# A change to a kernel

A Trainium2 kernel in Tile. Each change is traced through the code before it is run; then its result is given, and at the end why.

## The inputs

From the reference program:

~~~python
D_MODEL = 1024
BATCH = 1
SEQ = 256
DEPTH = 1
D_MIX = 1024
FOX_HEADS = 6
FOX_HEAD_DIM = 64
FOX_WIDTH = FOX_HEADS * FOX_HEAD_DIM
Q_BLOCK = 128
GLA_HEADS = 4
GLA_DV = 96
GLA_DK = 48
GLA_KWIDTH = GLA_HEADS * GLA_DK
GLA_VWIDTH = GLA_HEADS * GLA_DV
GLA_GATE_RANK = 16
GLA_GATE_TAU = 16.0
GLA_CHUNK = 64
POOL_WINDOWS = (2, 4, 8, 16)
POOL_GROUP = 64
POOL_WIDTH = len(POOL_WINDOWS) * POOL_GROUP
IN_SPLITS = (FOX_WIDTH, FOX_WIDTH, FOX_WIDTH, FOX_HEADS,
             GLA_KWIDTH, GLA_KWIDTH, GLA_VWIDTH, GLA_VWIDTH, GLA_GATE_RANK,
             POOL_WIDTH)
IN_OFFSETS = tuple(int(o) for o in np.cumsum(IN_SPLITS)[:-1])
N_IN = sum(IN_SPLITS)
FORGET_OFFSET = 3 * FOX_WIDTH
N_EXPERTS = 32
TOP_K = 4
D_EXPERT = 1024
SWIGLU_ALPHA = 1.702
SWIGLU_LIMIT = 7.0
MOE_BLOCK = 256
N_MOD = 6
LN_EPS = 1e-5
RMS_EPS = 1e-6
DEEPNORM_ALPHA = (2 * DEPTH) ** 0.25
DEEPNORM_BETA = (8 * DEPTH) ** -0.25
kernel_name = 'hybrid_fox_gla_pool_moe_deepnorm'
~~~

The reference program's inputs, by name, type and shape:

~~~text
x: float32 [1, 256, 1024]
c: float32 [1, 1024]
w_ada: float32 [1, 1024, 6144]
b_ada: float32 [1, 6144]
w_in: float32 [1, 1024, 2582]
b_in: float32 [1, 2582]
gla_w_a2: float32 [1, 16, 192]
gla_b_a: float32 [1, 192]
gla_norm_g: float32 [1, 384]
pool_w: float32 [1, 4, 64, 64]
pool_scale: float32 [1, 256]
w_out: float32 [1, 1024, 1024]
ln1_g: float32 [1, 1024]
ln1_b: float32 [1, 1024]
w_router: float32 [1, 1024, 32]
b_router: float32 [1, 32]
w_gate_up: float32 [1, 32, 1024, 2048]
b_gate_up: float32 [1, 32, 2048]
w_down: float32 [1, 32, 1024, 1024]
b_down: float32 [1, 32, 1024]
ln2_g: float32 [1, 1024]
ln2_b: float32 [1, 1024]
~~~

## The kernel

This version passes the check below. Parts that the changes do not touch are left out, as marked.

~~~python
from contextlib import ExitStack
import numpy as np
import concourse.bass as bass
import concourse.tile as tile
from concourse import mybir
from concourse._compat import with_exitstack
F32 = mybir.dt.float32
BF16 = mybir.dt.bfloat16
I32 = mybir.dt.int32
U32 = mybir.dt.uint32
AF = mybir.ActivationFunctionType
OP = mybir.AluOpType
AX = mybir.AxisListType
PSUM = bass.MemoryType.PSUM
P = 128
D = 1024
KT = D // P
S = 256
TT = S // P
NE = 32
TOPK = 4
# ... lines 22 to 29 stand in the diff
RANK = 16
TAU = 16.0
CH = 64
WINS = (2, 4, 8, 16)
PG = 64
# ... lines 35 to 37 left out
LN_EPS = 1e-5
RMS_EPS = 1e-6
NEG = -1e30
# ... lines 41 to 49 stand in the diff
R_ZB, R_BA, R_NG, R_G1, R_G2, R_L1G, R_L1B, R_L2G, R_L2B, R_END = 0, 4, 5, 6, 8, 10, 12, 14, 16, 18
def shape_constants():
    k = np.zeros((P, K_END), np.float32)
    i = np.arange(P)
    a, b = i[:, None], i[None, :]
    same = (a // CH) == (b // CH)
    k[:, K_ID:K_ID + P] = a == b
    k[:, K_TRIC:K_TRIC + P] = same & (a <= b)
    k[:, K_AFTC:K_AFTC + P] = same & (a > b)
    k[:, K_TRII:K_TRII + P] = a <= b
    k[:, K_TRII + P:K_TRII + 2 * P] = 1.0
    k[:, K_TRIS:K_TRIS + P] = a < b
    k[:, K_MASK + P:K_MASK + 2 * P] = np.where(b <= a, 0.0, NEG)
    k[:, K_IOTA:K_IOTA + CAP] = 1.0 + np.arange(CAP)
    k[:, K_E32:K_E32 + NE] = np.arange(NE)
    k[:, K_E4:K_E4 + P] = i[:, None] % 32 == 0
    k[:, K_I4:K_I4 + NE] = i[:, None] % 32 == np.arange(NE)
    s = np.arange(S)
    for w, win in enumerate(WINS):
        band = ((s[None, :] - a >= 0) & (s[None, :] - a < win)) / np.minimum(s + 1, win)[None, :]
        band = band - (s[None, :] == a)
        late = ((b - a >= 0) & (b - a < win)) / float(win) - (a == b)
# ... lines 72 to 81 stand in the diff
    rings = [ctx.enter_context(tc.tile_pool(name="ring", bufs=NA))]
    turn = [0]
    def ring_tile(name):
        i = 0
        if len(rings) > 1:
            i = int(turn[0] % (NA + NB) >= NA)
            turn[0] += 1
# ... lines 89 to 101 stand in the diff
    trii = kc[:, K_TRII:K_TRII + 2 * P]
    ones = kc[:, K_TRII + P:K_TRII + 2 * P]
    iota1 = kc[:, K_IOTA:K_IOTA + CAP]
# ... lines 105 to 111 stand in the diff
    gat = const.tile([P, TT, NE], F32, name="gat")
# ... lines 113 to 130 stand in the diff
        t = pool.tile([P, 8], F32, tag="rsq", name=name)
        V.tensor_scalar(t[:, :n], var, scale, eps, op0=OP.mult, op1=OP.add)
        G.tensor_tensor(o, t[:, :n], half[:, :n], op=OP.pow)
# ... lines 134 to 139 left out
    with tc.tile_pool(name="early", bufs=1) as ea, tc.tile_pool(name="late", bufs=1, side="right") as la_, \
            tc.tile_pool(name="pps", bufs=8, space=PSUM) as pps:
        def bank(name):
            return pps.tile([P, 512], F32, tag="b", name=name)
        ada, wz1 = [], []
        def load_ada1(cc):
            t = ring_tile(f"ada1_{cc}").rearrange("p (k s n) -> p k s n", k=KT, s=2)
            for h in range(2):
                SY.dma_start(t[:, :, h], w_ada[0, :, h * D + cc * 256:h * D + (cc + 1) * 256]
                             .rearrange("(k p) n -> p k n", p=P))
            ada.append(t.rearrange("p k s n -> p k (s n)"))
# ... lines 151 to 189 stand in the diff
                t = ring_tile(f"{nm}_{i}").rearrange("p (k n) -> p k n", n=D)
                SY.dma_start(t, w_ada[0, i * 512:(i + 1) * 512, j * D:(j + 1) * D].rearrange("(k p) n -> p k n", p=P))
# ... lines 192 to 210 stand in the diff
        V.tensor_mul(cond, cond, colv[:, 56:64])
        hT = la_.tile([P, KT, S], F32, tag="hT", name="hT")
        for q in range(4):
            b = bank(f"xT{q}").rearrange("p (k s) -> p k s", k=2)
            for kk in range(2):
# ... lines 216 to 221 left out
        zb = ea.tile([P, ZN + GKW + GVW], F32, name="zb")
        for r, c0, n in ((R_ZB, 0, 512), (R_ZB + 1, 512, 512), (R_ZB + 2, 1024, 512), (R_ZB + 3, 1536, ZN - 1536),
                         (R_BA, ZN, GKW), (R_NG, ZN + GKW, GVW)):
            b = bank(f"zb{r}")
            add_row(b[:, :n], r, n, True)
            A.copy(zb[:, c0:c0 + n], b[:, :n])
# ... lines 228 to 234 stand in the diff
                for k in range(KT):
                    g = slice(32 * (k // 2), 32 * (k // 2) + 32)
                    mm(b[g], cond[:, k:k + 1].to_broadcast([P, 32]), ada[cc][:, k], k % 2 == 0, k % 2 == 1)
                A.copy(part, b)
# ... lines 239 to 243 left out
            for q in range(4):
                mm(b[:, q // 2, q % 2], part[:, q * P:(q + 1) * P], kc[:, K_E4:K_E4 + P] if cc == 0 else ones, True, True)
            V.tensor_add(m1[:, :, 2 * cc:2 * cc + 2], b[:, :, :, 0],
                         colv[:, 0:16].rearrange("p (s k) -> p s k", s=2)[:, :, 2 * cc:2 * cc + 2])
            k = 2 * cc
# ... lines 249 to 275 stand in the diff
        G.memset(kz, 0.0)
        for m in range(6):
            for h2 in range(2):
                r = slice(64 * h2, 64 * h2 + 64)
                bias = colv[r, 48 + m:49 + m]
                src = pqk[m // 2][r, m % 2]
# ... lines 282 to 297 left out
        neg = ea.tile([P, TT, FH + GKW], F32, tag="tmp", name="neg")
        V.tensor_scalar(neg, lin, 0.0, None, op0=OP.min)
        V.scalar_tensor_tensor(lab, neg, 2.0, lin, op0=OP.mult, op1=OP.subtract)
        A.activation(lab, lab, AF.Exp)
        A.activation(lab, lab, AF.Ln, bias=1.0)
        V.tensor_sub(lab, neg, lab)
        ls = lab[:, :, 0:FH]
        la = lin[:, :, FH:]
# ... lines 306 to 313 left out
        for h in range(FH):
            r = 64 * (1 - h % 2)
            SY.dma_start(kz[r:r + 1, h], FT[h:h + 1])
        b = bank("pFq")
        mm(b[:, 0:FH], trii[:, :P], ls[:, 0], True, True)
        mm(b[:, FH:2 * FH], ones, ls[:, 0], True, False)
# ... lines 320 to 343 stand in the diff
        for a in range(2):
            b = bank(f"pq{a}")
            for j in range(2):
                r = slice(64 * j, 64 * j + 64)
                mm(b[r, :S], pw[r, a], pm[r, a], True, True)
            V.tensor_scalar(oT[:, 6 + a], b[:, :S], colv[:, 54 + a:55 + a], None, op0=OP.mult)
        ss = [ea.tile([P, FH, P], F32, tag="s0", name="sc0"), ea.tile([P, FH, S], F32, tag="s1", name="sc1")]
        for t in range(TT):
            n = (t + 1) * P
            s = ss[t]
            for h in range(FH):
                b = bank(f"ps{t}_{h}")
                mm(b[:, :n], qz[:, h, t * P:(t + 1) * P], kz[:, h, :n], True, True)
                V.scalar_tensor_tensor(s[:, h], b[:, :n], Fq[:, t * FH + h:t * FH + h + 1],
                                       kc[:, K_MASK + S - n:K_MASK + S], op0=OP.add, op1=OP.add)
            mx = ea.tile([P, FH], F32, tag="mx", name=f"mx{t}")
            V.tensor_reduce(mx, s, axis=AX.X, op=OP.max, negate=True)
            sm = ea.tile([P, FH], F32, tag="sm", name=f"sm{t}")
            for h in range(FH):
# ... lines 363 to 368 stand in the diff
                h = 2 * m + h2
                b = bank(f"ppT{h}")
                T.transpose(b[:, 0:P], ss[0][:, h], ident)
                for k in range(2):
                    T.transpose(b[:, (1 + k) * P:(2 + k) * P], ss[1][:, h, k * P:(k + 1) * P], ident)
                pT = ea.tile([P, 384], F32, tag=f"pT{h2}", name=f"pT{h}")
                A.copy(pT, b[:, :384])
                r = slice(64 * h2, 64 * h2 + 64)
                hd = slice(h * FD, (h + 1) * FD)
# ... lines 378 to 425 stand in the diff
            for n in range(3):
                t, r0 = n // 2, (n % 2) * CH
                b = bank(f"kv{a}{n}")
                mm(b[:, :192], kout[r0:r0 + CH, t, 2 * a:2 * a + 2, :].rearrange("p h d -> p (h d)"),
# ... lines 430 to 437 left out
        for t in range(TT):
            b = bank(f"at{t}").rearrange("p (h n) -> p h n", h=GH)
            at = la_.tile([P, GH, P], F32, tag=("eb", "kin")[t], name=f"at{t}")
# ... lines 441 to 455 left out
            ms = la_.tile([P, GH], F32, tag="ms", name=f"ms{t}")
            V.tensor_reduce(ms, sq.rearrange("p (h d) -> p h d", h=GH), axis=AX.X, op=OP.add)
            rs = la_.tile([P, GH], F32, tag="rsg", name=f"rsg{t}")
            rsqrt(rs, ms, 1.0 / GV, RMS_EPS, GH, la_, f"rtg{t}")
# ... lines 460 to 482 stand in the diff
            part = la_.tile([P, 512], F32, tag="part", name=f"row{j}")
            A.copy(part, b)
            b = bank(f"pcol{j}").rearrange("p (q m) -> p q m", q=4)
            for q in range(4):
                T.transpose(b[:, q], part[:, q * P:(q + 1) * P], ident)
            V.tensor_add(m2[:, j].rearrange("p (n q) -> p n q", n=2), b[:, :, 0:P:64].rearrange("p q n -> p n q"),
                         colv[:, 24 + 8 * j:32 + 8 * j].rearrange("p (n q) -> p n q", n=2))
        V.tensor_mul(hA, m2[:, 1], colv[:, 64:72])
        V.tensor_mul(hB, m2[:, 1], colv[:, 72:80])
        V.tensor_add(hB, hB, m2[:, 0])
# ... lines 493 to 499 stand in the diff
            for j in range(3):
                T.transpose(b[:, j], o_gla[:, t, j * P:(j + 1) * P], ident)
            A.copy(oT[:, 3:6, t * P:(t + 1) * P], b[:, 0:3])
        h2T = la_.tile([P, KT, S], F32, tag="hT", name="h2T")
        lgp = la_.tile([P, S], F32, name="lgp")
        lg = la_.tile([P, TT, NE], F32, name="lg")
        top = la_.tile([P, TT, 8], F32, name="top")
        tix = la_.tile([P, TT, 8], U32, name="tix")
        txf = la_.tile([P, TT, 8], F32, name="txf")
        ntop = la_.tile([P, TT], F32, name="ntop")
# ... lines 510 to 515 stand in the diff
                for k in (3, 4, 5):
                    mm(py[t][n], oT[:, k, t * P:(t + 1) * P], wo[k // 4][:, k % 4, n * 512:(n + 1) * 512], False, k == 5)
                y = xs[:, t, n * 512:(n + 1) * 512]
                V.scalar_tensor_tensor(y, y, ALPHA, py[t][n], op0=OP.mult, op1=OP.add)
# ... lines 520 to 525 left out
            for q in range(2):
# ... lines 527 to 530 left out
                for j in range(4):
                    k = 4 * q + j
                    o = h2T[:, k, t * P:(t + 1) * P]
                    if j % 2:
                        A.activation(o, b[:, j], AF.Identity, bias=hB[:, k:k + 1], scale=hA[:, k:k + 1])
                    else:
                        V.tensor_scalar(o, b[:, j], hA[:, k:k + 1], hB[:, k:k + 1], op0=OP.mult, op1=OP.add)
            b = bank(f"plg{t}")
# ... lines 539 to 577 stand in the diff
    wk = ctx.enter_context(tc.tile_pool(name="wk", bufs=2, side="right", reuse_waits="tile"))
    one = ctx.enter_context(tc.tile_pool(name="one", bufs=1, side="right", reuse_waits="tile"))
    g2p = one.tile([P, D], F32, name="g2p")
    bgu = one.tile([P, 512], F32, name="bgu")
    bdn = one.tile([NE, D], F32, tag="row", name="bdn")
# ... lines 583 to 603 left out
    def load_next():
        kind, e, f, a = jobs[done[0]]
        loaded.setdefault((kind, e), []).extend(f(*a))
        done[0] += 1
    def weights(kind, e):
        while len(loaded.get((kind, e), ())) < KT:
            load_next()
# ... lines 611 to 639 stand in the diff
            for kind in range(2):
                w = None if k == KT else up(k, kind)
                for hf in range(2):
                    o = gu[hf * 64:(hf + 1) * 64, kind]
# ... lines 644 to 653 left out
        A.activation(s, g, AF.Sigmoid, scale=SW_ALPHA)
        V.scalar_tensor_tensor(l, l, 1.0, g, op0=OP.add, op1=OP.mult)
        V.tensor_mul(l, l, s)
        return l
    def down(act, m, dn, yb, nm):
# ... lines 659 to 664 left out
        for f in range(KT):
            w = dn(f)
            for n in range(2):
                mm(b[n * 64:(n + 1) * 64], aT[:, f % 4, (f // 4) * 64:(f // 4) * 64 + 64],
                   w[:, n * 512:(n + 1) * 512], f == 0, f == KT - 1)
# ... lines 670 to 679 stand in the diff
            with tc.For_i(0, NE, 1) as e:
                n_e = nc.values_load(cnti[0:1, bass.ds(e, 1)], min_val=0, max_val=S)
                for pair in range(2):
                    with tc.If(n_e > CAP * (1 + 2 * pair)):
                        nm = f"x{pair}"
                        pc2 = one.tile([P, TT, 2], F32, tag="pc2", name=f"pc2{nm}")
                        gc2 = one.tile([P, TT, 2], F32, tag="gc2", name=f"gc2{nm}")
                        oh4 = one.tile([P, 4], F32, tag="oh4", name=f"oh4{nm}")
                        V.tensor_copy(oh4, ident[:, bass.ds(e * 4, 4)])
                        for m in range(2):
# ... lines 690 to 696 stand in the diff
                                t = one.tile([P, D], F32, tag="row", name=f"xu{nm}{m}_{k}_{kind}")
                                SY.dma_start(t, w_gate_up[0, bass.ds(e, 1), k * P:(k + 1) * P, kind * DE:(kind + 1) * DE]
                                             .rearrange("o k n -> (o k) n"))
                                return t
                            def dn(f):
                                t = one.tile([P, D], F32, tag="row", name=f"xd{nm}{m}_{f}")
                                SY.dma_start(t, w_down[0, bass.ds(e, 1), f * P:(f + 1) * P, :]
                                             .rearrange("o k n -> (o k) n"))
# ... lines 705 to 711 stand in the diff
        V.tensor_scalar(acc, w[0], cond[:, 0:1], None, op0=OP.mult)
        for k in range(1, KT):
            V.scalar_tensor_tensor(acc, w[k], cond[:, k:k + 1], acc, op0=OP.mult, op1=OP.add)
        for n in range(2):
            b = mps.tile([P, 512], F32, tag="m", name=f"pg2{n}")
            mm(b, ones, acc[:, n * 512:(n + 1) * 512], True, False)
            add_row(b, R_G2 + n, 512, False)
            V.tensor_scalar(g2p[:, n * 512:(n + 1) * 512], b, 1.0, None, op0=OP.add)
    def first_norm_rows():
        for i, r in enumerate((R_L1G, R_L1B)):
            for n in range(2):
                b = mps.tile([P, 512], F32, tag="m", name=f"pl{i}{n}")
                add_row(b, r + n, 512, True)
                for t in range(TT):
                    o, x1 = ax1[:, t, n * 512:(n + 1) * 512], n1[:, t, n * 512:(n + 1) * 512]
                    if i == 0:
                        V.scalar_tensor_tensor(o, x1, ALPHA, b, op0=OP.mult, op1=OP.mult)
                    else:
                        V.scalar_tensor_tensor(o, b, ALPHA, o, op0=OP.mult, op1=OP.add)
    def last_norm_rows():
        r = [wk.tile([P, D], F32, tag="yb", name="lnw0"), one.tile([P, D], F32, tag="row", name="lnw1")]
        for i, r0 in enumerate((R_L2G, R_L2B)):
            for n in range(2):
                b = mps.tile([P, 512], F32, tag="m", name=f"pln{i}{n}")
                add_row(b, r0 + n, 512, True)
                A.copy(r[i][:, n * 512:(n + 1) * 512], b)
        return r
    NP = NE // 2
    def slots(i):
        return dispatch(posm[:, :, 2 * i:2 * i + 2], gat[:, :, 2 * i:2 * i + 2], str(i))
    disp = {0: slots(0)}
    prev = None
    for i in range(NP):
# ... lines 745 to 778 stand in the diff
        V.tensor_add(r, r, ax1[:, t])
        st6 = one.tile([P, 2, 6], F32, tag=f"st{t}", name=f"st6{t}")
        for n in range(2):
            V.bn_stats(st6[:, n], r[:, n * 512:(n + 1) * 512])
        mu, rs = layer_norm_stats(st6, one, f"b{t}")
        V.tensor_scalar(r, r, mu, rs, op0=OP.subtract, op1=OP.mult)
# ... lines 785 to 805 stand in the diff
    r = run_bass_kernel_spmd(nc, [arrays], core_ids=[0])
    return r.results[0]["out_0"]
~~~

## The check

Each version is built for the chip and then run in the instruction-level simulator with its race detector on. The run must end, and the outputs must be finite and agree with the reference within bounds. A version can fail by a data race, a semaphore race, a deadlock, NaN or inf, wrong values, a read of memory that it has not written, or a refusal by the build. The simulator fills memory that was never written with NaN and refuses most reads of bytes that still belong to an earlier tile. Tile gives a tile its slot at its first write; tiles of one tag take their slots in the order in which the code first writes them, while other ready work may be reordered; a deadlock over slots is found when the kernel is built.

## Change 1, to the kernel above

~~~diff
--- before.py
+++ after.py
@@ -22,8 +22,8 @@
 DE = 1024
 CAP = 64
 NA, NB = 5, 3
-PAIR_MORE, PAIR_G2 = 2, 1
-PAIR_MORE, PAIR_G2 = 2, 1
+PAIR_MORE, PAIR_G2 = 6, 5
+PAIR_MORE, PAIR_G2 = 6, 5
 FH, FD = 6, 64
 GH, GK, GV = 4, 48, 96
 GKW, GVW = GH * GK, GH * GV
@@ -41,9 +41,8 @@
 C_FQ, C_FK, C_FV, C_FF = 0, 384, 768, 1152
 C_GQ, C_GK, C_GV, C_GR, C_GA, C_PU = 1158, 1350, 1542, 1926, 2310, 2326
 N_IN = 2582
-O_FV, O_FF, O_GQ, O_GK, O_GA, O_PU, O_GV, O_GR, ZN = 0, 384, 390, 582, 774, 790, 1046, 1430, 1814
-Z1 = 1024
-PU1 = Z1 - O_PU
+O_FF, O_GQ, O_GK, O_GA, O_PU, O_FV, O_GV, O_GR, ZN = 0, 6, 198, 390, 406, 662, 1046, 1430, 1814
+Z1, FV1 = 1024, 362
 K_ID, K_TRIC, K_AFTC, K_TRII, K_TRIS, K_MASK, K_IOTA = 0, 128, 256, 384, 640, 768, 1024
 K_E32, K_E4, K_I4, K_BAND = 1088, 1120, 1248, 1280
 K_END = K_BAND + 4 * 384
@@ -72,10 +71,17 @@
         k[:, K_BAND + w * 384:K_BAND + w * 384 + S] = band
         k[:, K_BAND + w * 384 + S:K_BAND + (w + 1) * 384] = late
     return k
+def packed_columns(c, b_ada, b_in, pool_scale, ln1_g, ln1_b, b_router):
+    v = [b_ada[0], b_in[0, :C_FV], pool_scale[0], c[0], ln1_g[0], ln1_b[0], np.pad(b_router[0], (0, P - NE))]
+    return np.ascontiguousarray(np.concatenate(v).reshape(-1, P).T)
+def packed_rows(b_ada, b_in, gla_b_a, gla_norm_g, ln1_g, ln1_b, ln2_g, ln2_b):
+    b = b_in[0]
+    v = [np.concatenate([b[C_FF:C_GV], b[C_GA:], b[C_FV:C_FF], b[C_GV:C_GA]]), gla_b_a[0], gla_norm_g[0], b_ada[0, 2 * D:3 * D],
+         b_ada[0, 5 * D:], ln1_g[0], ln1_b[0], ln2_g[0], ln2_b[0]]
+    return np.ascontiguousarray(np.concatenate([np.pad(a, (0, -len(a) % 512)) for a in v]).reshape(R_END, 512))
 @with_exitstack
-def block_kernel(ctx: ExitStack, tc, x, c, w_ada, b_ada, w_in, b_in, gla_w_a2, gla_b_a, gla_norm_g,
-                 pool_w, pool_scale, w_out, ln1_g, ln1_b, w_router, b_router, w_gate_up, b_gate_up,
-                 w_down, b_down, ln2_g, ln2_b, consts, out):
+def block_kernel(ctx: ExitStack, tc, x, w_ada, w_in, gla_w_a2, pool_w, w_out, w_router, w_gate_up, b_gate_up,
+                 w_down, b_down, cols, rows, consts, out):
     nc = tc.nc
     V, A, G, T, SY = nc.vector, nc.scalar, nc.gpsimd, nc.tensor, nc.sync
     const = ctx.enter_context(tc.tile_pool(name="const", bufs=1))
@@ -89,13 +95,8 @@
         return rings[i].tile([P, 4096], F32, tag="w", name=name)
     def mm(o, l, r, start, stop, **kw):
         T.matmul(o, l, r, start=start, stop=stop, skip_group_check=True, **kw)
-    stg = const.tile([80, P], F32, name="stg")
-    A.dma_start(stg[56:64], c.rearrange("o (a p) -> (o a) p", p=P))
-    A.dma_start(stg[0:48], b_ada.rearrange("o (a p) -> (o a) p", p=P))
-    A.dma_start(stg[48:54], b_in[:, 0:C_FV].rearrange("o (a p) -> (o a) p", p=P))
-    A.dma_start(stg[54:56], pool_scale.rearrange("o (a p) -> (o a) p", p=P))
-    A.dma_start(stg[64:72], ln1_g.rearrange("o (a p) -> (o a) p", p=P))
-    A.dma_start(stg[72:80], ln1_b.rearrange("o (a p) -> (o a) p", p=P))
+    colv = const.tile([P, 81], F32, name="colv")
+    A.dma_start(colv, cols)
     kc = const.tile([P, K_BAND], F32, name="kc")
     A.dma_start(kc, consts[:, 0:K_BAND])
     ident = kc[:, K_ID:K_ID + P]
@@ -105,7 +106,6 @@
     n1 = const.tile([P, TT, D], F32, name="n1")
     xs = n1
     ax1 = const.tile([P, TT, D], F32, name="ax1")
-    colv = const.tile([P, 80], F32, name="colv")
     hA = const.tile([P, KT], F32, name="hA")
     hB = const.tile([P, KT], F32, name="hB")
     posm = const.tile([P, TT, NE], F32, name="posm")
@@ -113,18 +113,13 @@
     gT = const.tile([NE, S], F32, name="gT")
     cond = const.tile([P, KT], F32, name="cond")
     cnti = const.tile([P, NE + 1], I32, name="cnti")
-    rows = const.tile([R_END, 512], F32, name="rows")
-    V.memset(rows, 0.0)
-    def load_rows(r, src):
-        n = src.shape[1]
-        full = n // 512
-        if full:
-            A.dma_start(rows[r:r + full], src[:, :full * 512].rearrange("o (a n) -> (o a) n", n=512))
-        if n % 512:
-            A.dma_start(rows[r + full:r + full + 1, :n % 512], src[:, full * 512:])
+    row_a = const.tile([R_G1, 512], F32, name="row_a")
+    row_b = const.tile([R_END - R_G1, 512], F32, name="row_b")
+    A.dma_start(row_a, rows[0:R_G1])
+    A.dma_start(row_b, rows[R_G1:])
     def add_row(o, r, n, start):
-        T.matmul(o, ident[:R_END, r:r + 1].to_broadcast([R_END, P]), rows[:, :n], start=start, stop=True,
-                 skip_group_check=True)
+        src, r, m = (row_a, r, R_G1) if r < R_G1 else (row_b, r - R_G1, R_END - R_G1)
+        T.matmul(o, ident[:m, r:r + 1].to_broadcast([m, P]), src[:, :n], start=start, stop=True, skip_group_check=True)
     half = const.tile([P, 8], F32, name="half")
     V.memset(half, -0.5)
     def rsqrt(o, var, scale, eps, n, pool, name):
@@ -151,39 +146,34 @@
         def load_z1(cc):
             t = ring_tile(f"wz1_{cc}")[:, 0:2 * (C_FV + Z1)].rearrange("p (k n) -> p k n", k=2)
             r = w_in[0, cc * 256:(cc + 1) * 256, :].rearrange("(k p) n -> p k n", p=P)
-            SY.dma_start(t[:, :, 0:C_GV], r[:, :, 0:C_GV])
-            SY.dma_start(t[:, :, C_GV:], r[:, :, C_GA:C_PU + PU1])
+            o = C_FV + FV1
+            SY.dma_start(t[:, :, 0:o], r[:, :, 0:o])
+            SY.dma_start(t[:, :, o:o + O_GA], r[:, :, C_FF:C_GV])
+            SY.dma_start(t[:, :, o + O_GA:], r[:, :, C_GA:])
             wz1.append(t)
         load_ada1(0)
         SY.dma_start(xs, x[0].rearrange("(t p) d -> p t d", p=P))
         load_z1(0)
-        load_rows(R_ZB, b_in[:, C_FV:C_FV + 512])
-        load_rows(R_ZB + 1, b_in[:, C_FV + 512:C_GV])
-        A.dma_start(rows[R_ZB + 1:R_ZB + 2, C_GV - C_FV - 512:512], b_in[:, C_GA:C_PU + PU1])
-        A.dma_start(rows[R_ZB + 2:R_ZB + 3, 0:256 - PU1], b_in[:, C_PU + PU1:])
-        A.dma_start(rows[R_ZB + 2:R_ZB + 3, 256 - PU1:], b_in[:, C_GV:C_GV + 256 + PU1])
-        A.dma_start(rows[R_ZB + 3:R_ZB + 4, 0:ZN - 1536], b_in[:, C_GV + 256 + PU1:C_GA])
-        for r, src in ((R_BA, gla_b_a), (R_NG, gla_norm_g)):
-            load_rows(r, src)
-        for cc in range(1, 4):
-            load_ada1(cc)
-            load_z1(cc)
         bandt = ea.tile([P, 4, 384], F32, tag="s1", name="bandt")
         wa2 = ea.tile([RANK, GKW], F32, name="wa2")
         pw = ea.tile([P, 2, PG], F32, name="pw")
         wr = la_.tile([P, KT, NE], F32, name="wr")
-        br = la_.tile([P, 1], F32, name="br")
-        V.memset(br, 0.0)
-        A.dma_start(wa2, gla_w_a2[0])
-        A.dma_start(bandt, consts[:, K_BAND:].rearrange("p (w n) -> p w n", w=4))
-        A.dma_start(pw, pool_w[0].rearrange("(a b) c d -> (b c) a d", b=2))
+        load_ada1(1)
+        load_ada1(2)
+        load_z1(1)
+        load_ada1(3)
+        load_z1(2)
+        load_z1(3)
+        SY.dma_start(wa2, gla_w_a2[0])
         wz2 = []
         for i in range(2):
             t = ring_tile(f"wz2_{i}")[:, 0:4 * (ZN - Z1)].rearrange("p (k n) -> p k n", k=4)
             r = w_in[0, i * 512:(i + 1) * 512, :].rearrange("(k p) n -> p k n", p=P)
-            SY.dma_start(t[:, :, 256 - PU1:], r[:, :, C_GV:C_GA])
-            SY.dma_start(t[:, :, 0:256 - PU1], r[:, :, C_PU + PU1:])
+            SY.dma_start(t[:, :, 384 - FV1:], r[:, :, C_GV:C_GA])
+            SY.dma_start(t[:, :, 0:384 - FV1], r[:, :, C_FV + FV1:C_FF])
             wz2.append(t)
+        SY.dma_start(bandt, consts[:, K_BAND:].rearrange("p (w n) -> p w n", w=4))
+        SY.dma_start(pw, pool_w[0].rearrange("(a b) c d -> (b c) a d", b=2))
         def load_cols(j, nm):
             ts = []
             for i in range(2):
@@ -192,19 +182,14 @@
                 ts.append(t)
             return ts
         ada_g1 = load_cols(2, "adag1")
-        for r, src in ((R_G1, b_ada[:, 2 * D:3 * D]), (R_G2, b_ada[:, 5 * D:]), (R_L1G, ln1_g), (R_L1B, ln1_b),
-                       (R_L2G, ln2_g), (R_L2B, ln2_b)):
-            load_rows(r, src)
+        ada_m = [load_cols(3, "adam0")]
         wo = []
         for i in range(2):
             t = ring_tile(f"wo{i}").rearrange("p (k n) -> p k n", n=D)
             SY.dma_start(t, w_out[0, i * 512:(i + 1) * 512, :].rearrange("(k p) n -> p k n", p=P))
             wo.append(t)
-        A.dma_start(wr, w_router[0].rearrange("(k p) n -> p k n", p=P))
-        A.dma_start(br[0:NE], b_router.rearrange("o n -> n o"))
-        pc = bank("pc")
-        T.transpose(pc[:, 0:80], stg, ident[:80, :80])
-        V.tensor_copy(colv, pc[:, 0:80])
+        ada_m.append(load_cols(4, "adam1"))
+        SY.dma_start(wr, w_router[0].rearrange("(k p) n -> p k n", p=P))
         V.tensor_scalar(colv[:, 8:16], colv[:, 8:16], 1.0, None, op0=OP.add)
         V.tensor_scalar(colv[:, 32:40], colv[:, 32:40], 1.0, None, op0=OP.add)
         A.activation(cond, colv[:, 56:64], AF.Sigmoid)
@@ -228,7 +213,7 @@
         m1 = la_.tile([P, 2, KT], F32, name="m1")
         pqk = [bank(f"pqk{i}").rearrange("p (a s) -> p a s", a=2) for i in range(3)]
         pzt = [[bank(f"pz{t}{n}") for n in range(2)] for t in range(TT)]
-        for cc in range(4):
+        def modulate(cc):
             part = la_.tile([P, 512], F32, tag="part", name=f"part{cc}")
             if cc == 0:
                 b = bank(f"pp{cc}")
@@ -249,27 +234,32 @@
             V.tensor_scalar(hT[:, k], hT[:, k], m1[:, 1, k:k + 1], m1[:, 0, k:k + 1], op0=OP.mult, op1=OP.add)
             k = 2 * cc + 1
             A.activation(hT[:, k], hT[:, k], AF.Identity, bias=m1[:, 0, k:k + 1], scale=m1[:, 1, k:k + 1])
-            for kk in range(2):
-                k = 2 * cc + kk
-                w = wz1[cc][:, kk]
-                for m in range(6):
-                    mm(pqk[m // 2][:, m % 2], w[:, m * P:(m + 1) * P], hT[:, k], k == 0 and m % 2 == 0, k == KT - 1)
-                for t in range(TT):
-                    for n in range(2):
-                        mm(pzt[t][n], hT[:, k, t * P:(t + 1) * P], w[:, C_FV + n * 512:C_FV + (n + 1) * 512],
-                           k == 0, k == KT - 1)
-        z1 = ea.tile([P, TT, Z1], F32, name="z1")
-        z2 = la_.tile([P, TT, ZN - Z1], F32, name="z2")
-        for t in range(TT):
-            for n in (1, 0):
-                V.tensor_add(z1[:, t, n * 512:(n + 1) * 512], pzt[t][n], zb[:, n * 512:(n + 1) * 512])
+        modulate(0)
+        for k in range(KT):
+            if k % 2 == 1 and k < KT - 1:
+                modulate(k // 2 + 1)
+            w = wz1[k // 2][:, k % 2]
+            for m in range(6):
+                mm(pqk[m // 2][:, m % 2], w[:, m * P:(m + 1) * P], hT[:, k], k == 0 and m % 2 == 0, k == KT - 1)
+            for t in range(TT):
+                for n in range(2):
+                    mm(pzt[t][n], hT[:, k, t * P:(t + 1) * P], w[:, C_FV + n * 512:C_FV + (n + 1) * 512],
+                       k == 0, k == KT - 1)
+        z1 = ea.tile([P, TT, O_GV], F32, name="z1")
+        z2 = la_.tile([P, TT, ZN - O_GV], F32, name="z2")
+        for t in range(TT):
+            h = 512 - FV1
+            V.tensor_add(z1[:, t, h:O_FV], pzt[t][1], zb[:, h:O_FV])
+            V.tensor_add(z1[:, t, 0:h], pzt[t][0][:, FV1:], zb[:, 0:h])
+        for t in range(TT):
+            V.tensor_add(z1[:, t, O_FV:Z1], pzt[t][0][:, 0:FV1], zb[:, O_FV:Z1])
         u_ff = z1[:, :, O_FF:O_FF + FH]
         u_gq = z1[:, :, O_GQ:O_GQ + GKW]
         u_gk = z1[:, :, O_GK:O_GK + GKW]
         u_ga = z1[:, :, O_GA:O_GA + RANK]
-        z_fv = z1[:, :, 0:384]
-        z_gv = z2[:, :, O_GV - Z1:O_GV - Z1 + GVW]
-        z_gr = z2[:, :, O_GR - Z1:]
+        z_fv = z1[:, :, O_FV:]
+        z_gv = z2[:, :, 0:GVW]
+        z_gr = z2[:, :, GVW:]
         qz = ea.tile([P, FH, S], F32, tag="qz", name="qz")
         kz = ea.tile([P, FH, S], F32, tag="kz", name="kz")
         G.memset(qz, 0.0)
@@ -320,24 +310,14 @@
         mm(b[:, FH:2 * FH], trii[:, :P], ls[:, 1], False, True)
         Fq = ea.tile([P, 2 * FH], F32, name="Fq")
         V.tensor_copy(Fq, b[:, :2 * FH])
-        for t in range(TT):
-            for n in range(2):
-                b = bank(f"py{t}{n}")
-                h = (ZN - Z1) // 2
-                for k in range(KT):
-                    mm(b[:, :h], hT[:, k, t * P:(t + 1) * P], wz2[k // 4][:, k % 4, n * h:(n + 1) * h], k == 0, k == KT - 1)
-                V.tensor_add(z2[:, t, n * h:(n + 1) * h], b[:, :h], zb[:, Z1 + n * h:Z1 + (n + 1) * h])
         oT = ax1.rearrange("p t (k s) -> p (t k) s", s=S)
-        pu3 = ea.tile([P, TT, PG], F32, name="pu3")
-        V.tensor_copy(pu3[:, :, 0:PU1 - 3 * PG], z1[:, :, O_PU + 3 * PG:])
-        V.tensor_copy(pu3[:, :, PU1 - 3 * PG:], z2[:, :, 0:256 - PU1])
         pm = ea.tile([P, 2, S], F32, tag="pm", name="pm")
         for a in range(2):
             b = bank(f"pp{a}")
             for j in range(2):
                 w = 2 * a + j
                 r = slice(64 * j, 64 * j + 64)
-                u = pu3 if w == 3 else z1[:, :, O_PU + w * PG:O_PU + (w + 1) * PG]
+                u = z1[:, :, O_PU + w * PG:O_PU + (w + 1) * PG]
                 mm(b[r, :S], u[:, 0], bandt[:, w, 0:S], True, False)
                 mm(b[r, P:S], u[:, 1], bandt[:, w, S:384], False, True)
             A.copy(pm[:, a], b[:, :S])
@@ -363,6 +343,55 @@
                 A.activation(s[:, h], s[:, h], AF.Exp, bias=mx[:, h:h + 1], accum_out=sm[:, h:h + 1])
             V.reciprocal(sm, sm)
             V.tensor_mul(s, s, sm[:, :, None].to_broadcast([P, FH, n]))
+        def padded(name):
+            t = la_.tile([P, TT, GH, 64], F32, tag=name, name=name)
+            G.memset(t, 0.0)
+            return t
+        eb, qin, kin, kout = padded("eb"), padded("qin"), padded("kin"), padded("kout")
+        tmp = ea.tile([P, TT, GKW], F32, tag="tmp", name="tmp")
+        def heads(a):
+            return a.rearrange("p t (h d) -> p t h d", h=GH)
+        pb = bank("pb").rearrange("p (t n) -> p t n", t=TT)
+        pa = bank("pa").rearrange("p (t n) -> p t n", t=TT)
+        for t in range(TT):
+            mm(pb[:, t, :GKW], kc[:, K_TRIC:K_TRIC + P], la[:, t], True, True)
+        for t in range(TT):
+            mm(pa[:, t, :GKW], kc[:, K_AFTC:K_AFTC + P], la[:, t], True, True)
+        for t in range(TT):
+            A.activation(eb[:, t, :, :GK], pb[:, t, :GKW].rearrange("p (h d) -> p h d", h=GH), AF.Exp)
+        A.activation(tmp, pb[:, :, :GKW], AF.Exp, scale=-1.0)
+        V.tensor_mul(kin[:, :, :, :GK], heads(u_gk), heads(tmp))
+        tmp2 = ea.tile([P, TT, GKW], F32, tag="pm", name="tmp2")
+        A.activation(tmp2, pa[:, :, :GKW], AF.Exp)
+        V.tensor_mul(kout[:, :, :, :GK], heads(u_gk), heads(tmp2))
+        for t in range(TT):
+            V.scalar_tensor_tensor(qin[:, t, :, :GK], u_gq[:, t].rearrange("p (h d) -> p h d", h=GH), GK ** -0.5,
+                                   eb[:, t, :, :GK], op0=OP.mult, op1=OP.mult)
+        def tr_pairs(src, name, split=False):
+            d = la_.tile([P, GH if split else 2, S], F32, name=name)
+            b = bank(f"p{name}").rearrange("p (a s) -> p a s", a=2)
+            for a in range(2):
+                for t in range(TT):
+                    T.transpose(b[:, a, t * P:(t + 1) * P], src[:, t, 2 * a:2 * a + 2, :].rearrange("p h d -> p (h d)"), ident)
+            if split:
+                G.memset(d, 0.0)
+                V.tensor_copy(d[0:64, 0:GH:2], b[0:64])
+                A.copy(d[64:P, 1:GH:2], b[64:P])
+            else:
+                V.tensor_copy(d, b)
+            return d
+        ebT, qT, kT = tr_pairs(eb, "ebT"), tr_pairs(qin, "qT", True), tr_pairs(kin, "kT")
+        for n in range(2):
+            for t in range(TT):
+                b = bank(f"py{t}{n}")
+                h = (ZN - Z1) // 2
+                for k in range(KT):
+                    mm(b[:, :h], hT[:, k, t * P:(t + 1) * P], wz2[k // 4][:, k % 4, n * h:(n + 1) * h], k == 0, k == KT - 1)
+                o = O_GV - Z1 if n == 0 else 0
+                V.tensor_add(z2[:, t, n * h + o - O_GV + Z1:(n + 1) * h - O_GV + Z1], b[:, o:h],
+                             zb[:, Z1 + n * h + o:Z1 + (n + 1) * h])
+                if n == 0:
+                    V.tensor_add(z1[:, t, Z1:], b[:, :o], zb[:, Z1:O_GV])
         for m in range(3):
             po = bank(f"po{m}")
             for h2 in range(2):
@@ -378,48 +407,10 @@
                 mm(po[r, 0:S], z_fv[:, 0, hd], pT[:, 0:S], True, False)
                 mm(po[r, P:S], z_fv[:, 1, hd], pT[:, S:384], False, True)
             V.tensor_copy(oT[:, m], po[:, :S])
-        def padded(name):
-            t = la_.tile([P, TT, GH, 64], F32, tag=name, name=name)
-            G.memset(t, 0.0)
-            return t
-        eb, qin, kin, kout = padded("eb"), padded("qin"), padded("kin"), padded("kout")
-        tmp = ea.tile([P, TT, GKW], F32, tag="tmp", name="tmp")
-        def heads(a):
-            return a.rearrange("p t (h d) -> p t h d", h=GH)
-        pb = bank("pb").rearrange("p (t n) -> p t n", t=TT)
-        pa = bank("pa").rearrange("p (t n) -> p t n", t=TT)
-        for t in range(TT):
-            mm(pb[:, t, :GKW], kc[:, K_TRIC:K_TRIC + P], la[:, t], True, True)
-        for t in range(TT):
-            mm(pa[:, t, :GKW], kc[:, K_AFTC:K_AFTC + P], la[:, t], True, True)
-        for t in range(TT):
-            A.activation(eb[:, t, :, :GK], pb[:, t, :GKW].rearrange("p (h d) -> p h d", h=GH), AF.Exp)
-        A.activation(tmp, pb[:, :, :GKW], AF.Exp, scale=-1.0)
-        V.tensor_mul(kin[:, :, :, :GK], heads(u_gk), heads(tmp))
-        tmp2 = ea.tile([P, TT, GKW], F32, tag="pm", name="tmp2")
-        A.activation(tmp2, pa[:, :, :GKW], AF.Exp)
-        V.tensor_mul(kout[:, :, :, :GK], heads(u_gk), heads(tmp2))
-        for t in range(TT):
-            V.scalar_tensor_tensor(qin[:, t, :, :GK], u_gq[:, t].rearrange("p (h d) -> p h d", h=GH), GK ** -0.5,
-                                   eb[:, t, :, :GK], op0=OP.mult, op1=OP.mult)
-        def tr_pairs(src, name, split=False):
-            d = la_.tile([P, GH if split else 2, S], F32, name=name)
-            b = bank(f"p{name}").rearrange("p (a s) -> p a s", a=2)
-            for a in range(2):
-                for t in range(TT):
-                    T.transpose(b[:, a, t * P:(t + 1) * P], src[:, t, 2 * a:2 * a + 2, :].rearrange("p h d -> p (h d)"), ident)
-            if split:
-                G.memset(d, 0.0)
-                V.tensor_copy(d[0:64, 0:GH:2], b[0:64])
-                A.copy(d[64:P, 1:GH:2], b[64:P])
-            else:
-                V.tensor_copy(d, b)
-            return d
         sg = ea.tile([P, TT, GVW], F32, tag="kz", name="sg")
         A.activation(sg, z_gr, AF.Sigmoid)
         V.tensor_mul(sg, sg, z_gr)
         V.tensor_mul(sg, sg, zb[:, None, ZN + GKW:].to_broadcast([P, TT, GVW]))
-        ebT, qT, kT = tr_pairs(eb, "ebT"), tr_pairs(qin, "qT", True), tr_pairs(kin, "kT")
         st = {}
         sts = ea.tile([P, 2, 3, 192], F32, tag="qz", name="sts")
         for a in range(2):
@@ -460,23 +451,25 @@
             og = o_gla[:, t].rearrange("p (h d) -> p h d", h=GH)
             V.tensor_mul(og, po[:, :GVW].rearrange("p (h d) -> p h d", h=GH), rs[:, :, None].to_broadcast([P, GH, GV]))
             V.tensor_mul(o_gla[:, t], o_gla[:, t], sg[:, t])
-        acc = la_.tile([P, D], F32, name="acc")
-        def ada_sum(ts):
+        def ada_sum(ts, nm):
+            acc = la_.tile([P, D], F32, tag="acc", name=f"acc{nm}")
             V.tensor_scalar(acc, ts[0][:, 0], cond[:, 0:1], None, op0=OP.mult)
             for k in range(1, KT):
                 V.scalar_tensor_tensor(acc, ts[k // 4][:, k % 4], cond[:, k:k + 1], acc, op0=OP.mult, op1=OP.add)
-        ada_sum(ada_g1)
+            return acc
+        acc = ada_sum(ada_g1, "g1")
         g1p = la_.tile([P, D], F32, name="g1p")
         for n in range(2):
             b = bank(f"pg1{n}")
             mm(b, ones, acc[:, n * 512:(n + 1) * 512], True, False)
             add_row(b, R_G1 + n, 512, False)
             V.tensor_scalar(g1p[:, n * 512:(n + 1) * 512], b, 1.0, None, op0=OP.add)
-        for i in range(2):
-            G.tensor_mul(wo[i], wo[i], g1p[:, None, :].to_broadcast([P, 4, D]))
+        for k in range(4):
+            V.tensor_mul(wo[0][:, k], wo[0][:, k], g1p)
+            G.tensor_mul(wo[1][:, (k + 2) % 4], wo[1][:, (k + 2) % 4], g1p)
         m2 = la_.tile([P, 2, KT], F32, name="m2")
         for j in range(2):
-            ada_sum(load_cols(3 + j, f"adam{j}"))
+            acc = ada_sum(ada_m[j], f"m{j}")
             b = bank(f"pr{j}")
             for n in range(2):
                 mm(b[64 * n:64 * n + 64], ones[:, 0:64], acc[:, n * 512:(n + 1) * 512], True, True)
@@ -493,7 +486,7 @@
         py = [[bank(f"py{t}{n}") for n in range(2)] for t in range(TT)]
         for t in range(TT):
             for n in range(2):
-                for i, k in enumerate((6, 7, 0, 1, 2)):
+                for i, k in enumerate((0, 1, 2, 6, 7)):
                     mm(py[t][n], oT[:, k, t * P:(t + 1) * P], wo[k // 4][:, k % 4, n * 512:(n + 1) * 512], i == 0, False)
         for t in range(TT):
             b = bank(f"tg{t}").rearrange("p (j s) -> p j s", j=4)
@@ -510,6 +503,7 @@
         ge = la_.tile([P, TT, TOPK], F32, name="ge")
         gs = la_.tile([P, TT], F32, name="gs")
         msel = la_.tile([P, TT, NE], F32, name="msel")
+        oh = []
         for t in range(TT):
             st6 = la_.tile([P, 2, 6], F32, tag="st", name=f"st{t}")
             for n in range(2):
@@ -539,39 +533,40 @@
             for k in range(KT):
                 g = slice(32 * (k // 2), 32 * (k // 2) + 32)
                 mm(b[g, :P], wr[:, k], h2T[:, k, t * P:(t + 1) * P], k % 2 == 0, k % 2 == 1)
-            V.tensor_scalar(lgp[:, t * P:(t + 1) * P], b[:, :P], br, None, op0=OP.add)
+            V.tensor_scalar(lgp[:, t * P:(t + 1) * P], b[:, :P], colv[:, 80:81], None, op0=OP.add)
             b = bank(f"plt{t}")
             mm(b[:, 0:NE], lgp[:, t * P:(t + 1) * P], kc[:, K_I4:K_I4 + NE], True, True)
             V.tensor_copy(lg[:, t], b[:, 0:NE])
             V.max(top[:, t], lg[:, t])
             V.max_index(tix[:, t], top[:, t], lg[:, t])
             V.tensor_copy(txf[:, t], tix[:, t])
-            V.tensor_scalar(ntop[:, t:t + 1], top[:, t, 0:1], -1.0, None, op0=OP.mult)
-            oh = la_.tile([P, TOPK, NE], F32, tag="oh", name=f"oh{t}")
-            ohg = la_.tile([P, TOPK, NE], F32, tag="ohg", name=f"ohg{t}")
-            V.tensor_tensor(oh, kc[:, None, K_E32:K_E32 + NE].to_broadcast([P, TOPK, NE]),
+            oh.append(la_.tile([P, TOPK, NE], F32, name=f"oh{t}"))
+            V.tensor_tensor(oh[t], kc[:, None, K_E32:K_E32 + NE].to_broadcast([P, TOPK, NE]),
                             txf[:, t, :TOPK, None].to_broadcast([P, TOPK, NE]), op=OP.is_equal)
-            V.tensor_reduce(msel[:, t], oh.rearrange("p j e -> p e j"), axis=AX.X, op=OP.add)
-            A.activation(ge[:, t], top[:, t, :TOPK], AF.Exp, bias=ntop[:, t:t + 1], accum_out=gs[:, t:t + 1])
-            V.reciprocal(gs[:, t:t + 1], gs[:, t:t + 1])
-            V.tensor_scalar(ge[:, t], ge[:, t], gs[:, t:t + 1], None, op0=OP.mult)
-            V.tensor_mul(ohg, oh, ge[:, t, :, None].to_broadcast([P, TOPK, NE]))
-            V.tensor_reduce(gat[:, t], ohg.rearrange("p j e -> p e j"), axis=AX.X, op=OP.add)
-        b = bank("ppos")
-        tris = kc[:, K_TRIS:K_TRIS + P]
-        mm(b[:, 0:NE], tris, msel[:, 0], True, True)
-        mm(b[:, NE:2 * NE], ones, msel[:, 0], True, False)
-        mm(b[:, NE:2 * NE], tris, msel[:, 1], False, True)
-        mm(b[:, 2 * NE:3 * NE], ones, msel[:, 0], True, False)
-        mm(b[:, 2 * NE:3 * NE], ones, msel[:, 1], False, True)
-        for t in range(TT):
-            V.scalar_tensor_tensor(posm[:, t], b[:, t * NE:(t + 1) * NE], 1.0, msel[:, t], op0=OP.add, op1=OP.mult)
-        V.tensor_copy(cnti[:, 0:NE], b[:, 2 * NE:3 * NE])
-        V.tensor_reduce(cnti[:, NE:NE + 1], b[:, 2 * NE:3 * NE], axis=AX.X, op=OP.max)
-        b = bank("pgT")
-        for t in range(TT):
-            T.transpose(b[:NE, t * P:(t + 1) * P], gat[:, t], ident)
-        V.tensor_copy(gT, b[:NE, :S])
+            V.tensor_reduce(msel[:, t], oh[t].rearrange("p j e -> p e j"), axis=AX.X, op=OP.add)
+            b = bank(f"ppos{t}")
+            if t:
+                mm(b[:, 0:NE], ones, msel[:, 0], True, False)
+            mm(b[:, 0:NE], kc[:, K_TRIS:K_TRIS + P], msel[:, t], t == 0, True)
+            V.scalar_tensor_tensor(posm[:, t], b[:, 0:NE], 1.0, msel[:, t], op0=OP.add, op1=OP.mult)
+        def finish_routing():
+            for t in range(TT):
+                V.tensor_scalar(ntop[:, t:t + 1], top[:, t, 0:1], -1.0, None, op0=OP.mult)
+                A.activation(ge[:, t], top[:, t, :TOPK], AF.Exp, bias=ntop[:, t:t + 1], accum_out=gs[:, t:t + 1])
+                V.reciprocal(gs[:, t:t + 1], gs[:, t:t + 1])
+                V.tensor_scalar(ge[:, t], ge[:, t], gs[:, t:t + 1], None, op0=OP.mult)
+                V.tensor_mul(oh[t], oh[t], ge[:, t, :, None].to_broadcast([P, TOPK, NE]))
+                V.tensor_reduce(gat[:, t], oh[t].rearrange("p j e -> p e j"), axis=AX.X, op=OP.add)
+            b = bank("pcnt")
+            for t in range(TT):
+                mm(b[:, 0:NE], ones, msel[:, t], t == 0, t == TT - 1)
+            V.tensor_copy(cnti[:, 0:NE], b[:, 0:NE])
+            V.tensor_reduce(cnti[:, NE:NE + 1], b[:, 0:NE], axis=AX.X, op=OP.max)
+            b = bank("pgT")
+            for t in range(TT):
+                T.transpose(b[:NE, t * P:(t + 1) * P], gat[:, t], ident)
+            V.tensor_copy(gT, b[:NE, :S])
+        finish_routing()
     rings.append(ctx.enter_context(tc.tile_pool(name="ring2", bufs=NB, reuse_waits="tile")))
     eps = ctx.enter_context(tc.tile_pool(name="eps", bufs=1, space=PSUM, reuse_waits="tile"))
     mps = ctx.enter_context(tc.tile_pool(name="mps", bufs=2, space=PSUM, reuse_waits="tile"))
@@ -611,29 +606,31 @@
         return loaded.pop((kind, e))
     def dispatch(pcol, gcol, nm):
         pp = wk.tile([P, TT, 2, CAP], F32, tag="pp", name=f"pp{nm}")
-        pg = wk.tile([P, TT, 2, CAP], F32, tag="pg", name=f"pg{nm}")
-        V.tensor_tensor(pp, pcol[:, :, :, None].to_broadcast([P, TT, 2, CAP]),
-                        iota1[:, None, None, :].to_broadcast([P, TT, 2, CAP]), op=OP.is_equal)
-        V.tensor_tensor(pg, pp, gcol[:, :, :, None].to_broadcast([P, TT, 2, CAP]), op=OP.mult)
+        for t in range(TT):
+            V.tensor_tensor(pp[:, t], pcol[:, t, :, None].to_broadcast([P, 2, CAP]),
+                            iota1[:, None, :].to_broadcast([P, 2, CAP]), op=OP.is_equal)
         xg = wk.tile([P, KT, P], F32, tag="xg", name=f"xg{nm}")
-        for q in range(2):
-            b = mps.tile([P, 4, P], F32, tag="m", name=f"pxg{nm}_{q}")
-            for j in range(4):
-                k = 4 * q + j
-                for t in range(TT):
-                    mm(b[:, j], n1[:, t, k * P:(k + 1) * P], pp[:, t].rearrange("p a s -> p (a s)"), t == 0, t == TT - 1)
-            for j in range(4):
-                k = 4 * q + j
-                if j % 2:
-                    A.activation(xg[:, k], b[:, j], AF.Identity, bias=hB[:, k:k + 1], scale=hA[:, k:k + 1])
-                else:
-                    V.tensor_scalar(xg[:, k], b[:, j], hA[:, k:k + 1], hB[:, k:k + 1], op0=OP.mult, op1=OP.add)
-        b = mps.tile([P, S], F32, tag="m", name=f"psg{nm}")
-        for t in range(TT):
-            T.transpose(b[:, t * P:(t + 1) * P], pg[:, t].rearrange("p a s -> p (a s)"), ident)
-        sg = wk.tile([P, S], F32, tag="sgt", name=f"sg{nm}")
-        A.copy(sg, b)
-        return xg, sg
+        bs = [mps.tile([P, 4, P], F32, tag="m", name=f"pxg{nm}_{q}") for q in range(2)]
+        for t in range(TT):
+            for k in range(KT):
+                mm(bs[k // 4][:, k % 4], n1[:, t, k * P:(k + 1) * P], pp[:, t].rearrange("p a s -> p (a s)"),
+                   t == 0 and k % 4 == 0, t == TT - 1)
+        for k in range(KT):
+            if k % 2:
+                A.activation(xg[:, k], bs[k // 4][:, k % 4], AF.Identity, bias=hB[:, k:k + 1], scale=hA[:, k:k + 1])
+            else:
+                V.tensor_scalar(xg[:, k], bs[k // 4][:, k % 4], hA[:, k:k + 1], hB[:, k:k + 1], op0=OP.mult, op1=OP.add)
+        def gates():
+            pg = wk.tile([P, TT, 2, CAP], F32, tag="pg", name=f"pg{nm}")
+            for t in range(TT):
+                V.tensor_tensor(pg[:, t], pp[:, t], gcol[:, t, :, None].to_broadcast([P, 2, CAP]), op=OP.mult)
+            b = mps.tile([P, S], F32, tag="m", name=f"psg{nm}")
+            for t in range(TT):
+                T.transpose(b[:, t * P:(t + 1) * P], pg[:, t].rearrange("p a s -> p (a s)"), ident)
+            sg = wk.tile([P, S], F32, tag="sgt", name=f"sg{nm}")
+            A.copy(sg, b)
+            return sg
+        return xg, gates
     def gate_up(xg, m, up, oh4, nm):
         gu = eps.tile([P, 2, 512], F32, tag="gu", name=f"gu{nm}")
         for k in range(KT + 1):
@@ -670,10 +667,10 @@
         V.tensor_copy(yb[m * CAP:(m + 1) * CAP, 0:512], b[0:64])
         A.copy(yb[m * CAP:(m + 1) * CAP, 512:1024], b[64:128])
     ya = eps.tile([P, TT, 2, 512], F32, name="ya")
-    def combine(sg, yb, last):
+    def combine(sg, yb, first=False):
         for t in range(TT):
             for n in range(2):
-                mm(ya[:, t, n], sg[:, t * P:(t + 1) * P], yb[:, n * 512:(n + 1) * 512], False, last)
+                mm(ya[:, t, n], sg[:, t * P:(t + 1) * P], yb[:, n * 512:(n + 1) * 512], first, True)
     def more_slots():
         top_count = nc.values_load(cnti[0:1, NE:NE + 1], min_val=0, max_val=S)
         with tc.If(top_count > CAP):
@@ -690,7 +687,8 @@
                             V.tensor_scalar(pc2[:, :, m:m + 1], posm[:, :, bass.ds(e, 1)],
                                             -float(CAP * (1 + 2 * pair + m)), None, op0=OP.add)
                             V.tensor_copy(gc2[:, :, m:m + 1], gat[:, :, bass.ds(e, 1)])
-                        xg, sg = dispatch(pc2, gc2, nm)
+                        xg, gates = dispatch(pc2, gc2, nm)
+                        sg = gates()
                         yb = wk.tile([P, D], F32, tag="yb", name=f"yb{nm}")
                         for m in range(2):
                             def up(k, kind):
@@ -705,7 +703,7 @@
                                 return t
                             act = gate_up(xg, m, up, oh4, f"{nm}{m}")
                             down(act, m, dn, yb, f"{nm}{m}")
-                        combine(sg, yb, False)
+                        combine(sg, yb)
     def last_scale():
         w = weights("gate2", 0)
         acc = one.tile([P, D], F32, tag="row", name="acc2")
@@ -745,34 +743,38 @@
         if i == PAIR_MORE:
             while done[0] < 12 * i + (2 if i >= PAIR_G2 else 0) + NA + NB:
                 load_next()
-            combine(*prev, False)
+            combine(*prev)
             prev = None
             more_slots()
             tc.no_sync_barrier()
             disp[i] = slots(i)
-        xg, sg = disp[i]
+        xg, gates = disp.pop(i)
         yb = wk.tile([P, D], F32, tag="yb", name=f"yb{i}")
         for m in range(2):
             e = 2 * i + m
             wu = weights("up", e)
             act = gate_up(xg, m, lambda k, kind: wu[k][:, kind * DE:(kind + 1) * DE], ident[:, 4 * e:4 * e + 4], str(e))
-            if e == 0:
-                for t in range(TT):
-                    for n in range(2):
-                        mm(ya[:, t, n], gT[:, t * P:(t + 1) * P], bdn[:, n * 512:(n + 1) * 512], True, False)
-                first_norm_rows()
-            elif m == 0 and prev is not None:
-                combine(*prev, False)
-            if m == 1 and i + 1 < NP and i + 1 != PAIR_MORE:
-                disp[i + 1] = slots(i + 1)
-            if m == 1 and i + 1 == NP:
-                lnw = last_norm_rows()
+            if m == 0:
+                sg = gates()
+                if prev is not None:
+                    combine(*prev, first=i == 1)
+                if i == 3:
+                    for t in range(TT):
+                        for n in range(2):
+                            mm(ya[:, t, n], gT[:, t * P:(t + 1) * P], bdn[:, n * 512:(n + 1) * 512], False, True)
+                if i == PAIR_G2:
+                    last_scale()
+            else:
+                if i + 1 < NP and i + 1 != PAIR_MORE:
+                    disp[i + 1] = slots(i + 1)
+                if i == 4:
+                    first_norm_rows()
+                if i + 1 == NP:
+                    lnw = last_norm_rows()
             wd = weights("down", e)
             down(act, m, lambda f: wd[f], yb, str(e))
-            if e == 2 * PAIR_G2 - 1:
-                last_scale()
         prev = (sg, yb)
-    combine(*prev, True)
+    combine(*prev)
     for t in range(TT):
         r = wk.tile([P, D], F32, tag="xg", name=f"r{t}")
         V.tensor_mul(r, ya[:, t].rearrange("p a b -> p (a b)"), g2p)
@@ -785,21 +787,22 @@
         V.tensor_mul(r, r, lnw[0])
         V.tensor_add(r, r, lnw[1])
         SY.dma_start(out[0, t * P:(t + 1) * P, :], r)
-_INS = ["x", "c", "w_ada", "b_ada", "w_in", "b_in", "gla_w_a2", "gla_b_a", "gla_norm_g", "pool_w", "pool_scale",
-        "w_out", "ln1_g", "ln1_b", "w_router", "b_router", "w_gate_up", "b_gate_up", "w_down", "b_down",
-        "ln2_g", "ln2_b"]
+_INS = ["x", "w_ada", "w_in", "gla_w_a2", "pool_w", "w_out", "w_router", "w_gate_up", "b_gate_up", "w_down", "b_down"]
+def laid_out(**a):
+    r = {n: np.ascontiguousarray(a[n]) for n in _INS}
+    r["cols"] = packed_columns(*(np.asarray(a[n]) for n in ("c", "b_ada", "b_in", "pool_scale", "ln1_g", "ln1_b", "b_router")))
+    r["rows"] = packed_rows(*(np.asarray(a[n]) for n in ("b_ada", "b_in", "gla_b_a", "gla_norm_g", "ln1_g", "ln1_b",
+                                                         "ln2_g", "ln2_b")))
+    r["consts"] = shape_constants()
+    return r
 def kernel(**inputs):
     import concourse.bacc as bacc
     from concourse.bass_utils import run_bass_kernel_spmd
     nc = bacc.Bacc("TRN2", target_bir_lowering=False, num_devices=1)
     arrays, args = {}, []
-    for name in _INS:
-        a = np.ascontiguousarray(inputs[name])
+    for name, a in laid_out(**inputs).items():
         arrays[f"in_{name}"] = a
         args.append(nc.dram_tensor(f"in_{name}", a.shape, mybir.dt.from_np(a.dtype), kind="ExternalInput").ap())
-    k = shape_constants()
-    arrays["in_consts"] = k
-    args.append(nc.dram_tensor("in_consts", k.shape, F32, kind="ExternalInput").ap())
     args.append(nc.dram_tensor("out_0", (1, S, D), F32, kind="ExternalOutput").ap())
     with tile.TileContext(nc) as tc:
         block_kernel(tc, *args)
~~~

### Trace

**Step 1. The diff, hunk by hunk.**
- Constants: `PAIR_MORE, PAIR_G2` go from 2, 1 to 6, 5. The column map of z is reordered, with `FV1 = 362`.
- Inputs: `packed_columns` and `packed_rows` replace the small DMAs. `stg` and `br` go; `colv` is [128, 81]; `rows` becomes `row_a` [6, 512] and `row_b` [12, 512].
- Loads: wz1/wz2 columns, SY order, tag "w" (5 slots); adam0 and adam1 are loaded early.
- `modulate(cc)` is interleaved with the k loop (tag "b", 8 banks).
- z1/z2 split moves; `pu3` goes; the wz2 matmuls and the po loop move after the GLA preparation.
- `ada_sum` takes tag "acc"; wo scaling is split between V and G; py k order changes.
- Routing: `oh0`/`oh1`, `ppos{t}`, `finish_routing`.
- Experts: `dispatch` holds two "m" banks; `gates` is deferred; the flags on `ya`, the bias at i == 3, the first norm rows at i == 4 and `last_scale` at i == 5 change.
- Host code: `_INS` and `laid_out`.

**Step 2. Packed columns.** 6144+768+256+1024+1024+1024+128 = 10368 = 81·128. Columns are b_ada 0–47, b_in 48–53, pool_scale 54–55, c 56–63, ln1 64–79, router 80. The reads `colv[:, 56:64]`, `48 + m`, `54 + a`, `64:72`, `72:80` and `80:81` match. `A.dma_start(colv, cols)` precedes the first read.

**Step 3. Packed rows.** The first array is 390+272+384+768 = 1814, padded to 2048: rows 0–3. Then 192 gives row 4, 384 row 5, and six arrays of 1024 give rows 6–17, which is `R_END`. In `add_row`, r = 6 selects `row_b`, local row 0, m = 12; `ident[:12, 0:1]` picks it. Padding is zero, so nothing is unwritten. The dictionary order of `laid_out` (11 names, cols, rows, consts) equals the signature.

**Step 4. wz1 columns.** o = 768+362 = 1130. `t[0:1130]` takes w 0:1130; `t[1130:1520]` takes 1152:1542 (390); `t[1520:1792]` takes 2310:2582 (272). The tile width is 1792. PSUM columns 0–361 hold FV and 362–1023 hold FF to PU. With h = 150, `z1[150:662]` takes bank 1 (512 columns), `z1[0:150]` takes bank 0 from 362, and `z1[662:1024]` takes 0:362. The biases in zb use the same positions. This agrees.

**Step 5. wz2 columns.** The width is 790: 0:22 is w 1130:1152, and 22: is w 1542:2310. h = 395. For n = 0, o = 22: z2 gets 0:373 from b[22:395], zb from 1046; `z1[:, t, Z1:]` gets b[:22] with zb[1024:1046]. For n = 1, z2 gets 373:768. z2 is 768 wide. The last 22 columns of `z_fv` are first read in the po loop, which follows this block, so they are written. PU lies wholly in 406:662, before any wz2 result, so dropping `pu3` leaves no missing source.

**Step 6. The modulate loop.** k = 0 uses hT[0] from modulate(0); k = 1 calls modulate(1), k = 3 calls modulate(2), k = 5 calls modulate(3), k = 7 calls none. Each hT[k] is modulated before its matmul. The three pqk and four pzt banks leave one bank for the modulate tiles, in the same first-write order as before: modulate(0), pqk, pzt, modulate(1). Part of the function body (239–243) is left out.

**Step 7. Does the ring of 5 close a cycle?** The writes are ada1_0, wz1_0, ada1_1, ada1_2, wz1_1, ada1_3, wz1_2, wz1_3, wz2_0, wz2_1, adag1 ×2, adam0 ×2, wo ×2, adam1 ×2.
The sixth needs ada1_0, read in modulate(0). The sixteenth (wo1) needs a wz2 slot, and the wz2 matmuls now stand after the scores, whose `kz` rows come by `SY.dma_start(kz[...], FT...)`, written later on the same queue. If the slot-blocked load held SY, that would be a cycle: load, wz2 matmul, score banks, kz DMA, load.
The slot rule orders only the writes of tag "w"; the kz DMA is other work and becomes ready from FT and the earlier memset of kz, so it may be placed ahead of wo1. The scores then run, the wz2 reads end and the slots free.
For adam1_1 the live set is adam0_1, wo0, wo1, adam1_0, adam1_1, and adam0_0 is read by `ada_sum(ada_m[0])`, which needs no adam1 data. There is no cycle, provided the queue is reordered this way.

**Step 8. Reused tags in the moved block.** tmp2 ("pm") follows the pq reads of pm; tmp ("tmp") follows neg; s0 and s1 stay live until po and no printed line takes them meanwhile. sts ("qz") and sg ("kz") still follow the scores. bandt ("s1") is read before sc1 is written. Successive "acc" tiles are each read before the next is needed.

**Step 9. Routing.** ppos0: tris with start. ppos1: ones·msel0 with start, then tris·msel1 without; this is the old sum. The count in `pcnt` equals the old columns 64:96. `oh0`/`oh1` need separate slots: `tr_pairs` holds three tiles live under distinct names without a tag, so a name serves as the tag. gat and gT are written before the experts run.

**Step 10. Dispatch flags.** bs[0] and bs[1] fill both "m" slots. At t = 0, k = 0, start clears bank 0's bits; k = 1..3 without start overwrite, since the Trainium skill (PSUM) states that a matmul without `first_mm` overwrites where the bit is clear. k = 4 does the same in the other bank. At t = 1 everything accumulates. Both are evacuated before `psg` needs a slot.

**Step 11. ya.** It has four banks, with two for gu and two for mps: 8. At i = 1, `combine(*prev, first=i == 1)` gives each of the four banks one start. i = 2 accumulates; at i = 3 gT·bdn is added without start, where every bit is set. At i = 6 prev (pair 5) is combined before `more_slots`, then None skips it. Pairs 0 to 15 each enter once, the bias once.

**Step 12. Lifetimes.** bdn has tag "row", one slot: read at i = 3; the next "row" is acc2 at i = 5, then `more_slots` at 6. pp of pair i is read by gates at m = 0, before pp of i+1 at m = 1. sg(i) and sg(i−1) fill two "sgt" slots. `first_norm_rows` reads n1 and writes ax1, read in the tail.

**Step 13. gate2 in the ring of 8.** The jobs list is left out. `12 * i + 2 + 8` at i = 6 gives 82: 72 for pairs 0–5, 2 for gate2, 8 ahead. If gate2 precedes up10, up10 and down10 fill the remaining six slots; `last_scale` is emitted before up11 asks for the ninth. This closes for either placement near pair 5.

**Step 14. Space.** The constants grow by 2048 + 4 − 512 = 1540 bytes, while the early pool loses 336 and the late pool about 180. The growth is small and the total cannot be formed from the printed lines.

**Step 15. Forecast.** Column maps, flags and lifetimes agree. The riskiest new access is the wo1 load ahead of the kz DMA on SY, closed by the slot rule ordering only tag "w" writes and by kz depending on FT and the earlier `G.memset(kz, 0.0)`. The residual risks are that queue order and the unformed space total. A pass is forecast.

Verdict before the run: it passes the check (chance of passing: 77 in 100).

### Result

The version passed the check.

## Why change 1 passed

A near version deadlocked:

~~~text
DeadlockException: Deadlock detected!
Tile d12_1_2288 (needed by I-2289, InstDMACopy from kernel.py::586) is waiting for a slot of tag 'w' of pool 'ring2' (bufs=3); all of that tag's slots are held by adag2_1_2098, d12_0_2286, g12_3_2284.
Tile g13_1_2292 (needed by I-2293, InstDMACopy from kernel.py::582) is waiting for a slot of tag 'w' of pool 'ring' (bufs=5); all of that tag's slots are held by adag2_0_2096, g12_0_2278, g12_1_2280, g12_2_2282, g13_0_2290.
If the tiles on a line above must be live at the same time, raise bufs= for their tag or give some of them another tag.
  line 807, in kernel: with tile.TileContext(nc) as tc:
~~~

From that version to this one:

~~~diff
--- before.py
+++ after.py
@@ -763,5 +763,5 @@
                         for n in range(2):
                             mm(ya[:, t, n], gT[:, t * P:(t + 1) * P], bdn[:, n * 512:(n + 1) * 512], False, True)
-                if i == PAIR_G2 + 1:
+                if i == PAIR_G2:
                     last_scale()
             else:
~~~

The easiest place to break is the preload before `more_slots()`. At i = 6, `while done[0] < 12 * i + (2 if i >= PAIR_G2 else 0) + NA + NB` runs the job count to 72 + 2 + 8 = 82. Eight tiles are then loaded ahead, as many as the ring's 5 + 3 slots. That works only if gate2's two tiles have already been read. `if i == PAIR_G2:` with `last_scale()` does this at i = 5.

The near version had `if i == PAIR_G2 + 1:`, so `last_scale` came at i = 6, after the preload and `more_slots()`. Its message lists the result. `adag2_0_2096` and `adag2_1_2098` still hold slots, with g12_0 to g12_3, d12_0 and g13_0 in the other six. d12_1 and g13_1 wait. Ten tiles need eight slots. Likely the tiles for expert 12 and 13 cannot be released either, because their reads stand after the conditional block and `tc.no_sync_barrier()`. The deciding rule, slots freed by readers that must be able to run, comes from the message and the code.

On a chip. No chip run of this version is shown, and a pass in the simulator leaves that open.

The trace in hindsight. The forecast was right. Step 13 decided it: it counted 82 correctly as 72, 2 and 8 ahead, and found `last_scale` before the ninth slot is asked for. It did not go on to say that the eight preloaded tiles need adag2's two slots back before `more_slots()`, which is the real constraint.

Step 13 rested on the left-out jobs list, step 6 on left-out lines of `modulate`, and step 7 on the scheduler placing the kz DMA ahead of a slot-blocked load. The pass settles the queue doubt of step 7 and the space doubt of step 14 for this build.

To carry over. When a preload fills every slot of a ring ahead of a barrier such as `tc.no_sync_barrier()`, count the tiles still unread at that point, and check that each earlier tile's last reader is written before that barrier.
